# A change to a kernel

A Trainium2 kernel in Tile. Each change is traced through the code before it is run; then its result is given, and at the end why.

## The inputs

From the reference program:

~~~python
D_MODEL = 1024
BATCH = 1
SEQ = 256
DEPTH = 1
HEAD_DIM = 64
N_HEADS_A = 8
N_KV_A = 2
GQA_GROUP = N_HEADS_A // N_KV_A
N_HEADS_B = 8
WIDTH_A = N_HEADS_A * HEAD_DIM
WIDTH_B = N_HEADS_B * HEAD_DIM
KV_WIDTH_A = N_KV_A * HEAD_DIM
IN_WIDTH = WIDTH_A + 2 * KV_WIDTH_A + 3 * WIDTH_B
D_FF = 2816
CONV_WIDTH = 3
GRID_W = 64
ROPE_THETA = 10000.0
ROPE_AXIS_DIM = HEAD_DIM // 2
Q_BLOCK = 128
DIL_BLOCK = 64
DILATED_PATTERNS = ((128, 1), (512, 4), (2048, 16))
NORM_EPS = 1e-6
NEG_INF = -1e30
DEPTH_2 = 2
CTX_LEN = 256
ATT_HEADS = 8
ATT_HEAD_DIM = 64
ATT_QK_DIM = ATT_HEADS * 2 * ATT_HEAD_DIM
ATT_V_DIM = ATT_HEADS * 2 * ATT_HEAD_DIM
ROPE_BASE = 10000.0
ROPE_PAIRS = ATT_HEAD_DIM // 4
SSD_D_INNER = 2 * D_MODEL
SSD_HEAD_DIM = 64
SSD_HEADS = SSD_D_INNER // SSD_HEAD_DIM
SSD_GROUPS = 8
SSD_STATE = 128
SSD_CONV = 5
SSD_CHUNK = 128
SSD_CONV_DIM = SSD_D_INNER + 2 * SSD_GROUPS * SSD_STATE
D_FF_2 = 4 * D_MODEL
N_BRANCH = 2
N_MOD = 6
_drawn_inputs = setup_inputs
def setup_inputs(seed=0):
    out = dict(first_inputs(seed))
    for name, value in second_inputs(seed + 1).items():
        if name != "x":
            out[name + "_2"] = value
    return out
def setup_inputs(seed=0):
    import zlib
    import numpy as np
    out = dict(_drawn_inputs(seed))
    spreads = {}
    factors = {'conv_b': 4.52,
     'norm_mix_g_2': 4.553,
     'conv_b_2': 8.0,
     'ssd_d_2': 8.0,
     'ssd_norm_g_2': 7.683,
     'lambda_q1_2': 4.79,
     'lambda_k1_2': 8.0,
     'lambda_q2_2': 8.0,
     'lambda_k2_2': 8.0,
     'attn_subln_g_2': 8.0}
    for name, (base, spread) in spreads.items():
        noise = np.random.default_rng([zlib.crc32(name.encode()), seed]).standard_normal(out[name].shape)
        drawn = base * np.exp(spread * noise) if base else spread * noise
        out[name] = __import__('jax').numpy.asarray(drawn.astype(out[name].dtype))
    for name, factor in factors.items():
        out[name] = (out[name] * factor).astype(out[name].dtype)
    return out
~~~

## The kernel

This version passes the check below. Parts that the changes do not touch are left out, as marked.

~~~python
# ... lines 1 to 5 stand in the diff
import concourse.tile as tile
from concourse import mybir
from concourse.bass_utils import run_bass_kernel_spmd
F32 = mybir.dt.float32
F32R = mybir.dt.float32r
I32 = mybir.dt.int32
# ... lines 12 to 17 stand in the diff
SEGS = (slice(256, 512), slice(0, 256))
EPS = 1e-6
ADD, SUB, MUL, MIN, MAX = ALU.add, ALU.subtract, ALU.mult, ALU.min, ALU.max
B1_W = {"n1": 8, "n2": 8, "cb": 44, "cw": 132, "qag": 64, "kag": 64, "qbc": 1, "kbc": 1}
B1_O, _o = {}, 0
# ... lines 23 to 36 left out
VEC_N = _o
# ... lines 38 to 43 left out
def bmid(ap, n):
    p, w = ap.shape
    return ap.rearrange("p (o w) -> p o w", o=1).broadcast_to([p, n, w])
def blast(ap, n):
# ... lines 48 to 54 stand in the diff
     [[("ao", 0)], [("ao", 1)], [("o", 2)], [("o", 3)], [], [], [], []]),
)
class Stream:
    def __init__(self, gen):
# ... lines 59 to 64 left out
class Build:
    def __init__(self, tc, aps, es, stop=None):
        self.tc, self.nc, self.a, self.es, self.stop = tc, tc.nc, aps, es, stop
        self.pin = False
    def pool(self, name, bufs=1, space=None, reuse=None, side=None):
        kw = {} if side is None else {"side": side}
        if space is not None:
            kw["space"] = space
        if reuse:
            kw["reuse_waits"] = reuse
        return self.tc.tile_pool(name=name, bufs=bufs, **kw)
    def wload(self, src, nk=8, cols=256):
        nc = self.nc
        raw = self.wraw.tile([P, 8, 256], F32, tag="raw", name="raw")
        nc.sync.dma_start(raw[:, :nk, :cols], src)
        w = []
        for c in range(0, cols, 128):
            hi = self.whl.tile([P, 8, 128], F32R, tag="whi", name="whi")
            lo = self.whl.tile([P, 8, 128], F32R, tag="wlo", name="wlo")
            r = raw[:, :nk, c:c + 128]
            h = hi[:, :nk, :]
            nc.scalar.copy(h, r)
            nc.vector.tensor_tensor(out=lo[:, :nk, :], in0=r, in1=h.bitcast(F32), op=SUB)
            w.append((hi, lo))
        return w
    def wloadB(self, src, pool, bufs):
        nc = self.nc
        raw = self.wraw.tile([P, 8, 256], F32, tag="raw", name="raw")
        nc.sync.dma_start(raw, src)
        hi = pool.tile([P, 8, 256], F32R, tag="whB", name="whB", bufs=bufs)
        lo = pool.tile([P, 8, 256], F32R, tag="wlB", name="wlB", bufs=bufs)
        for c in range(0, 256, 128):
            r, h = raw[:, :, c:c + 128], hi[:, :, c:c + 128]
            nc.scalar.copy(h, r)
            nc.vector.tensor_tensor(out=lo[:, :, c:c + 128], in0=r, in1=h.bitcast(F32), op=SUB)
        return hi, lo
    def mmA_g(self, out, w, m, x, tok, nk=8, k0=0, start=True, stop=True):
        whi, wlo = w[m]
        xhi, xlo = x
        for k in range(nk):
            a, b = whi[:, k, :], wlo[:, k, :]
            xh, xl = xhi(k0 + k, tok), xlo(k0 + k, tok)
# ... lines 107 to 110 left out
    def mmA(self, *args, **kw):
        for _ in self.mmA_g(*args, **kw):
            pass
# ... lines 114 to 117 left out
        for _ in self.mmH_g(*args, **kw):
            pass
    def mmB_g(self, out, w, x, tok, ks=range(8), start=True):
        whi, wlo = w
        xhi, xlo = x
        kw = dict(skip_group_check=len(ks) < 8)
        for k in ks:
            xh, xl = xhi(k, tok), xlo(k, tok)
            self.mmul(out, xh, whi[:, k, :], start=start and k == 0, stop=False, **kw)
            self.mmul(out, xh, wlo[:, k, :], start=False, stop=False, **kw)
            self.mmul(out, xl, whi[:, k, :], start=False, stop=k == 7, **kw)
            yield 3 * 256
    def mmB(self, *args, **kw):
        for _ in self.mmB_g(*args, **kw):
            pass
    def split(self, hi, lo, src):
        nc = self.nc
        nc.scalar.copy(hi, src)
        nc.vector.tensor_tensor(out=lo, in0=src, in1=hi.bitcast(F32), op=SUB)
    def rsqrt(self, v, pool, n, tag="nw"):
        nc = self.nc
        p = v.shape[0]
        ti = pool.tile([p, n], F32, tag=tag + "t", name="nwt")
        y = pool.tile([p, n], F32, tag=tag + "y", name="nwy")
        nc.vector.tensor_scalar(out=ti.bitcast(I32), in0=v.bitcast(I32), scalar1=1, scalar2=None,
                                op0=ALU.arith_shift_right)
        nc.vector.tensor_scalar(out=y.bitcast(I32), in0=ti.bitcast(I32), scalar1=-1.0,
                                scalar2=float(0x5F3759DF), op0=MUL, op1=ADD)
        for _ in range(3):
            nc.vector.tensor_tensor(out=ti, in0=y, in1=y, op=MUL)
            nc.vector.scalar_tensor_tensor(out=ti, in0=ti, scalar=-0.5, in1=v, op0=MUL, op1=MUL)
            nc.vector.scalar_tensor_tensor(out=y, in0=ti, scalar=1.5, in1=y, op0=ADD, op1=MUL)
        return y
    def fnorm(self, src, kts, n, dim, pool):
        nc = self.nc
        pool = self.cp
        acc = pool.tile([P, n], F32, tag="sqa", name="sqa")
        for i, k in enumerate(kts):
            if i == 0:
                nc.scalar.activation(out=acc, in_=src(k), func=AF.Square)
            else:
# ... lines 159 to 172 stand in the diff
        y = pool.tile([P, nt], F32, tag=f"nty{nt}", name="nty")
        nc.vector.tensor_scalar(out=ti.bitcast(I32), in0=v.bitcast(I32), scalar1=1, scalar2=None,
                                op0=ALU.arith_shift_right)
        nc.vector.tensor_scalar(out=y.bitcast(I32), in0=ti.bitcast(I32), scalar1=-1.0,
                                scalar2=float(0x5F3759DF), op0=MUL, op1=ADD)
        for c in (-3.0, -12.0, -768.0):
            for t in range(nt):
                o = slice(t, t + 1)
                nc.vector.tensor_scalar(out=ti[:, o], in0=y[:, o], scalar1=y[:, o], scalar2=v[:, o], op0=MUL, op1=MUL)
            for t in range(nt):
                o = slice(t, t + 1)
                nc.vector.scalar_tensor_tensor(out=y[:, o], in0=ti[:, o], scalar=c, in1=y[:, o], op0=ADD, op1=MUL)
        dg = pool.tile([P, n], F32, tag=f"ndg{nt}", name="ndg")
        pr = self.psC.tile([P, 512], F32, tag="C", name="psr")
        for t in range(nt):
            o = slice(t * P, (t + 1) * P)
            nc.vector.tensor_scalar(out=dg[:, o], in0=self.con("ident"), scalar1=y[:, t:t + 1], scalar2=-1.0 / 8192,
                                    op0=MUL, op1=MUL)
            self.mmul(pr[:, o], self.one1, dg[:, o], start=True, stop=True)
        return pr[:, :n]
# ... lines 193 to 195 left out
    def v1(self, k, i=0, n=None):
        o = B1_O[k] + i
        return self.vb1[:, o:o + (B1_W[k] if n is None else n)]
# ... lines 199 to 201 left out
    def setup(self):
        nc, a, es = self.nc, self.a, self.es
        cp = self.cp = es.enter_context(self.pool("const"))
        self.wraw = es.enter_context(self.pool("wraw", 3))
        self.hp = es.enter_context(self.pool("hp"))
        self.dr = es.enter_context(self.pool("dr", space=DRAM))
        self.mm = es.enter_context(self.pool("mm", 3, space=PSUM))
        self.psA = es.enter_context(self.pool("psA", 2, space=PSUM))
        self.psB = es.enter_context(self.pool("psB", 1, space=PSUM))
        self.psC = es.enter_context(self.pool("psC", 1, space=PSUM))
        self.psD = es.enter_context(self.pool("psD", 1, space=PSUM))
        self.cons = cp.tile([P, CON_N], F32, name="cons")
        self.vecs = cp.tile([P, VEC_N], F32, name="vecs")
        self.one1 = cp.tile([P, P], F32, name="one1")
        nc.vector.memset(self.one1, 1.0)
    def hview(self, hi, lo):
        return (lambda k, t: hi[:, k, t], lambda k, t: lo[:, k, t])
    def transpose(self, out, in_):
        n = in_.shape[0]
        i = self.nc.tensor.transpose(out, in_, self.con("ident")[:n, :n])
        if self.pin:
            self.tc.keep_in_program_order(i)
    def mmul(self, *args, **kw):
        i = self.nc.tensor.matmul(*args, **kw)
        if self.pin:
            self.tc.keep_in_program_order(i)
# ... lines 228 to 234 stand in the diff
        nc.scalar.activation(out=th, in_=cT, func=AF.Tanh, scale=0.5)
        ch = wk.tile([P, 16], F32, name="chalf")
        nc.vector.tensor_scalar(out=ch, in0=cT, scalar1=0.5, scalar2=None, op0=MUL)
        nc.vector.scalar_tensor_tensor(
            out=cs[:, :, 0:2], in0=th.rearrange("p (k r) -> p k r", r=2), scalar=1.0,
            in1=ch.rearrange("p (k r) -> p k r", r=2), op0=ADD, op1=MUL)
        self.mod = [cp.tile([P, 48, 2], F32, name=f"mod{l}") for l in range(2)]
    def ada(self, l, j, pool):
        for _ in self.ada_g(l, j, pool, (self.psD, "D")):
            pass
    def ada_g(self, l, j, pool, psum, pend=None):
        nc = self.nc
        ps = psum[0].tile([P, 512], F32, tag=psum[1], name="psada")
        for i in range(2):
            raw = pool.tile([P, 8, 256], F32, tag="araw", name="araw", bufs=2)
            nc.sync.dma_start(raw, self.a["ada"][l, 2 * j + i])
            for kk in range(2):
                for q in range(4):
                    self.mmul(ps[32 * q:32 * q + 32, i * 256:(i + 1) * 256], self.cs[:, 2 * q + kk, :],
                                     raw[:, 2 * q + kk, :], start=kk == 0, stop=kk == 1,
                                     skip_group_check=True)
                yield 1024
        sb = pool.tile([P, 512], F32, tag="adasb", name="adasb")
        nc.scalar.copy(sb, ps)
        def later():
            pt = psum[0].tile([P, 512], F32, tag=psum[1], name="psadat")
            for i in range(4):
                self.transpose(pt[:, i * 128:(i + 1) * 128], sb[:, i * 128:(i + 1) * 128])
            m = self.mod[l][:, 4 * j:4 * j + 4, :]
            nc.vector.tensor_reduce(
                out=m, in_=pt.rearrange("p (t q r) -> p t r q", t=4, q=4)[:, :, 0:2, :], axis=AX.X, op=ADD)
            nc.vector.tensor_tensor(out=m, in0=m, in1=blast(self.vec(f"adab{l}", 4 * j, 4), 2), op=ADD)
        if pend is None:
            later()
        else:
            pend.append(later)
    def modcoef(self, l, which, g, col):
        nc = self.nc
        t = self.cp.tile([P, 8], F32, tag=f"A{which}{col}", name="Acoef")
        nc.vector.scalar_tensor_tensor(out=t, in0=self.mod[l][:, which * 8:which * 8 + 8, col], scalar=1.0,
                                       in1=g, op0=ADD, op1=MUL)
        return t
    def block1(self, xl, xc):
        nc, a = self.nc, self.a
        S = 256
# ... lines 280 to 287 stand in the diff
            raw = self.wraw.tile([P, 8, 256], F32, tag="raw", name="raw")
            wkv = [wf.tile([P, 8, 256], F32R, tag=n, name=n, bufs=2) for n in ("whB", "wlB")]
            for q in range(2):
                ks = slice(4 * q, 4 * q + 4)
# ... lines 292 to 334 stand in the diff
                for x in range(2):
                    nc.vector.tensor_tensor(out=gs[:, :, 32 * x:32 * x + 32],
# ... lines 337 to 346 stand in the diff
                    pend.pop(0)()
            def b4(ap, n):
                return ap.rearrange("p t (o d) -> p t o d", o=1).broadcast_to([P, 2, n, ap.shape[2]])
            def h64(ap):
# ... lines 351 to 374 stand in the diff
                        if t == 1 and i == 4:
                            flush()
                        yield n
                return ps
            def turn4(y, dst, scale=None):
                pt = self.mm.tile([P, 512], F32, tag="mm", name="ptq")
                for i in range(2):
                    for t in range(2):
                        self.transpose(pt[:, i * 256 + t * 128:i * 256 + t * 128 + 128], y[:, t, i * 128:(i + 1) * 128])
                p3 = pt.rearrange("p (i t) -> p i t", i=2)
                if scale is None:
                    nc.scalar.copy(dst, p3)
                else:
                    nc.scalar.activation(out=dst, in_=p3, func=AF.Identity, scale=scale)
            ready = set()
            def qk_g(ci, nm, q):
                ps = yield from products(ci)
                ps = ps.rearrange("p (t h d) -> p t h d", t=2, h=4)
                rs = hstat(ps, 4)
                if nm == "qa":
                    y = rope(ps, 4, tabs["q"])
                    nc.vector.tensor_scalar(out=sq8[:, :, 4 * q:4 * q + 4], in0=rs, scalar1=0.125, scalar2=None, op0=MUL)
# ... lines 397 to 403 stand in the diff
                          None if nm == "qa" else self.v1(nm + "c"))
                    ready.add((nm, q))
                pend.append(later)
            def v_g(ci, q):
                ps = yield from products(ci)
                for t in range(2):
                    nc.scalar.activation(out=vB[:, t, q * 256:(q + 1) * 256], in_=ps[:, t * 256:(t + 1) * 256], func=AF.Identity,
                                         scale=rt[:, t:t + 1])
                ready.add(("vb", q))
            def kv():
                p3 = pskv.rearrange("p (t c) -> p t c", t=2)
                for t in range(2):
                    nc.scalar.activation(out=vA[:, t, :], in_=p3[:, t, 128:], func=AF.Identity, scale=rt[:, t:t + 1])
# ... lines 417 to 423 stand in the diff
            mix = {"a": [wk.tile([P, 4, S], F32R, name="m" + n) for n in ("hi", "lo")]}
            sm, o, ss = {}, {}, {}
            for grp in "ab":
                sm[grp] = wk.tile([P, 2, 8], F32, name="sm" + grp)
                o[grp] = wk.tile([P, 2, 8, 64], F32, tag="o", name="o" + grp, bufs=2)
                ss[grp] = wk.tile([P, 2, 2], F32, name="ss" + grp)
            po = {}
            def scores(grp, h):
                j, rows = h // 2, slice(64 * (h % 2), 64 * (h % 2) + 64)
                q_, k_ = (qT["qa"][rows, j, :], qT["ka"][rows, h // 4, :]) if grp == "a" else (qT["qb"][rows, j, :], qT["kb"][rows, j, :])
                ps = self.psA.tile([P, 512], F32, tag="A", name="pss")
# ... lines 435 to 448 stand in the diff
                    src, sc = pr, [1.0, 1.0]
                for t in range(2):
                    nc.scalar.activation(out=pr[:, t, :], in_=src[:, t, :], func=AF.Exp, scale=sc[t],
                                         bias=mx[:, t:t + 1], accum_out=sm[grp][:, t, h:h + 1])
                return pr
            def turn(pr):
                pt = self.psB.tile([P, 512], F32, tag="B", name="ptp")
# ... lines 456 to 462 stand in the diff
                q, hh = h // 4, h % 4
                if hh == 0:
                    po[grp, q] = (self.psC if q == 0 else self.psD).tile([P, 512], F32, tag="CD"[q], name="po")
                ps = po[grp, q]
                for t in range(2):
                    for kt in range(2):
                        v = vA[:, kt, q * 64:(q + 1) * 64] if grp == "a" else vB[:, kt, h * 64:(h + 1) * 64]
                        self.mmul(ps[:, t * 256 + hh * 64:t * 256 + hh * 64 + 64], pT[:, kt, t * 128:(t + 1) * 128], v,
                                  start=kt == 0, stop=kt == 1, skip_group_check=True)
                if hh == 3:
                    hs = slice(4 * q, 4 * q + 4)
                    s = sm[grp][:, :, hs]
# ... lines 475 to 481 stand in the diff
                    v = wk.tile([P, 2], F32, name="mv" + grp)
                    nc.vector.tensor_tensor(out=v, in0=ss[grp][:, :, 0], in1=ss[grp][:, :, 1], op=ADD)
                    nc.vector.tensor_scalar(out=v, in0=v, scalar1=1.0 / 512, scalar2=EPS, op0=MUL, op1=ADD)
                    r = self.rsqrt(v, wk, 2, tag="mr" + grp)
                    og = wk.tile([P, 512], F32, tag="og", name="og")
                    nc.sync.dma_start(og, a["oab"]["ab".index(grp)])
                    for t in range(2):
                        v = o[grp][:, t].rearrange("p h d -> p (h d)")
                        nc.vector.scalar_tensor_tensor(out=v, in0=v, scalar=r[:, t:t + 1], in1=og, op0=MUL, op1=MUL)
            def mixed(grp):
                if grp == "b":
# ... lines 493 to 499 stand in the diff
                                           o[grp][:, t].rearrange("p h d -> p (h d)")[:, (2 * i + m) * 128:(2 * i + m + 1) * 128])
                    self.split(mhi[:, 2 * i:2 * i + 2], mlo[:, 2 * i:2 * i + 2], pt.rearrange("p (m t) -> p m t", m=2))
            wo, pso = {}, {}
            def wout_g(c, half):
                if half == 0:
                    w = self.wloadB(a["w_out"][c], wf, 2)
                    wo[c] = [[v[:, :, m * 128:(m + 1) * 128] for v in w] for m in range(2)]
                    pso[c] = self.mm.tile([P, 512], F32, tag="mm", name="psx")
                for m in range(2):
                    for k in range(4 * half, 4 * half + 4):
                        whi, wlo = wo[c][m]
                        out = pso[c][:, m * 256:(m + 1) * 256]
                        xh, xl_ = [v[:, k - 4 * half, :S] for v in mix["ab"[half]]]
                        self.mmul(out, whi[:, k, :], xh, start=k == 0 and m == 0, stop=False, skip_group_check=True)
# ... lines 514 to 540 stand in the diff
            n, prs, pts = len(units), {}, {}
            steps = B1_STEP
            for i in range(n + 2):
                step = steps[i] * 256
# ... lines 545 to 549 left out
                if i > 1:
                    grp, h = units[i - 2]
                    while grp == "b" and ("vb", h // 4) not in ready:
                        bg.run(1)
                    weigh(grp, h, pts.pop(i - 2))
                bg.run(step)
                if 0 < i <= n:
                    pts[i - 1] = turn(prs.pop(i - 1))
# ... lines 558 to 592 stand in the diff
                for i in range(2):
                    self.mmA(us[i], w, i, hx, tk)
                for i, u in enumerate(us):
                    ci = 2 * m + i
                    y = wk.tile([P, S], F32, tag=f"cy{i}", name="cy", bufs=4)
                    nc.scalar.activation(out=y, in_=u, func=AF.Identity, scale=self.v1("cw", 44 + ci, 1),
                                         bias=self.v1("cb", ci, 1))
                    nc.vector.scalar_tensor_tensor(out=y[:, 1:], in0=u[:, :S - 1], scalar=self.v1("cw", ci, 1),
                                                   in1=y[:, 1:], op0=MUL, op1=ADD)
                    nc.vector.scalar_tensor_tensor(out=y[:, :S - 1], in0=u[:, 1:], scalar=self.v1("cw", 88 + ci, 1),
                                                   in1=y[:, :S - 1], op0=MUL, op1=ADD)
                    ys.append(y)
                nc.scalar.activation(out=ys[0], in_=ys[0], func=AF.Gelu_apprx_tanh)
                nc.vector.tensor_tensor(out=ys[0], in0=ys[0], in1=ys[1], op=MUL)
                self.split(ghi[:, m, :], glo[:, m, :], ys[0])
            gx = self.hview(ghi, glo)
            h0 = self.new_h()
            self.mix_h(0, xc, 1, wk, h0)
            for c in range(4):
                ps = [self.mm.tile([P, 512], F32, tag="mm", name=f"psd{m}") for m in range(2)]
# ... lines 613 to 631 left out
    def mix_h(self, l, x, col, wk, h):
        A = self.modcoef(l, 1, self.vec(f"nmix{l}"), col)
        self.modulated(wk, x, 256 * col, A, lambda k: self.mod[l][:, k, col:col + 1], *h)
    def new_h(self):
        return (self.hp.tile([P, 8, 512], F32R, tag="hhi", name="hhi"), self.hp.tile([P, 8, 512], F32R, tag="hlo", name="hlo"))
    def dt_part(self, l, hx):
        nc, a = self.nc, self.a
        with ExitStack() as es:
            wk = es.enter_context(self.pool("dtw", reuse="tile"))
            w = self.wload(a["w_dt"][l], cols=128)
            ps = self.mm.tile([P, 512], F32, tag="mm", name="psdt")
            self.mmH(ps, w, 0, hx, SEGS)
            T = lambda n: wk.tile([64, 512], F32, name=n)
            v, e, w1, q, dtT = T("dv"), T("de"), T("dw"), T("dq"), T("dtT")
# ... lines 646 to 663 left out
            cp = self.cp
# ... lines 665 to 667 left out
            pt = self.psB.tile([P, 512], F32, tag="B", name="ptdt")
# ... lines 669 to 683 left out
            pt = self.psB.tile([P, 512], F32, tag="B", name="ptcs")
# ... lines 685 to 694 left out
    def attention(self, l, hx, NQ):
# ... lines 696 to 699 left out
        with ExitStack() as es:
# ... lines 701 to 719 left out
                t1 = wk.tile([P, 256], F32, tag="rt", name="rt", bufs=2)
# ... lines 721 to 725 left out
            half = lambda c: slice(64 * c, 64 * c + 64)
            lat, ctx = slice(0, 256), slice(256, 512)
            def v_g(p, t2s):
                if p not in Vs:
                    Vs[p] = (wk.tile([P, 4, 256], F32, tag="V", name="V", bufs=2), self.wloadB(a["w_v"][l, p], wk, 1))
                V, w = Vs[p]
                for t2 in t2s:
                    ps = self.mm.tile([P, 512], F32, tag="mm", name="psv2")
                    for t in range(2):
                        tt = 2 * t2 + t
                        yield from self.mmB_g(ps[:, t * 256:(t + 1) * 256], w, hx, slice(tt * 128, (tt + 1) * 128))
                    nc.scalar.copy(V[:, 2 * t2:2 * t2 + 2, :], ps.rearrange("p (a b) -> p a b", a=2))
            def qk_g(h):
# ... lines 739 to 752 left out
                ps = self.mm.tile([P, 512], F32, tag="mm", name="psk2")
# ... lines 754 to 757 left out
                ps = self.mm.tile([P, 512], F32, tag="mm", name="psq2")
# ... lines 759 to 774 left out
            def scores(h, us):
# ... lines 776 to 782 left out
                pr = []
                for c in range(2):
                    ps = self.psA.tile([P, 512], F32, tag="A", name="pss2")
                    pt_ = wk.tile([P, 512], F32, tag=f"pr{c}", name="pr2", bufs=2)
                    mx = wk.tile([P, 2], F32, tag=f"mx{c}", name="mx2", bufs=2)
# ... lines 788 to 810 left out
                pT = wk.tile([P, 4, 128], F32, tag="pT", name="pT2", bufs=2)
# ... lines 812 to 825 left out
                junk = wk.tile([P, 128], F32, tag="junk", name="junk")
# ... lines 827 to 884 left out
        tq = slice(0, NQ)
# ... lines 886 to 895 left out
            ps = self.mm.tile([P, 512], F32, tag="mm", name="psao")
# ... lines 897 to 902 left out
        tq = slice(0, NQ)
        w = self.wload(self.a["w_" + g][l, c])
        for m in range(2):
            ps = self.mm.tile([P, 512], F32, tag="mm", name="ps" + g)
# ... lines 907 to 912 left out
    def fill_g(self, l, jobs, hx, att, NQ, wk, tags=("th", "th")):
        for job, c in jobs:
# ... lines 915 to 918 left out
    def ssd(self, l, hx, NQ, att):
        nc, a = self.nc, self.a
        lat_only = NQ == 256
        tq = slice(0, NQ)
        self.yd = None if lat_only else self.dr.tile([8, P, 512], F32, tag="yd", name="yd")
        ys = []
        SQ = self.ssq = self.cp.tile([P, 512], F32, tag="ssq", name="ssq")
        with ExitStack() as es:
# ... lines 927 to 948 left out
                ps = self.mm.tile([P, 512], F32, tag="mm", name="psB")
                yield from self.mmA_g(ps, w, 0, hx, slice(0, 512))
                conv(ps, 512, 16 + g, BT)
                ps = self.mm.tile([P, 512], F32, tag="mm", name="psC")
# ... lines 953 to 958 left out
                    ps = self.mm.tile([P, 512], F32, tag="mm", name="psxs")
# ... lines 960 to 966 left out
                    ps = self.mm.tile([P, 512], F32, tag="mm", name="psz")
# ... lines 968 to 1064 left out
                    py = self.psA.tile([P, 512], F32, tag="A", name="psy")
# ... lines 1066 to 1129 left out
            self.pin = False
        return ys
    def ysplit(self, l, kt, hi, lo, y):
        nc = self.nc
        gv = self.vec(f"ssdg{l}", kt, 1)
        nc.scalar.activation(out=hi, in_=y, func=AF.Identity, scale=gv)
        nc.vector.scalar_tensor_tensor(out=lo, in0=y, scalar=gv, in1=hi.bitcast(F32), op0=MUL, op1=SUB)
    def merge_mlp(self, l, hx, ys, NQ, xsrc, es_x, es_op):
        nc, a = self.nc, self.a
        last = l == 1
        tq = slice(0, NQ)
        cols = range(NQ // 256)
        segs = (tq,) if last else SEGS
        xp = es_x.enter_context(self.pool(f"x{l + 1}", reuse="tile", side="right"))
        xs = []
        for col in cols:
            t = xp.tile([P, 8, 256], F32, name=f"x{l}{col}")
            nc.sync.dma_start(t, xsrc[col])
            xs.append(t)
        with ExitStack() as es:
            wk = es.enter_context(self.pool("mg", reuse="tile"))
# ... lines 1151 to 1157 stand in the diff
                for kt in range(8):
                    t = wk.tile([P, 512], F32, tag="yr", name="yr", bufs=3)
                    nc.sync.dma_start(t, self.yd[kt])
                    self.ysplit(l, kt, yh[:, kt, :], yl[:, kt, :], t)
                    ys[kt] = (yh[:, kt, :], yl[:, kt, :])
            yx = (lambda k, t: ys[k][0][:, t], lambda k, t: ys[k][1][:, t])
            for c in range(4):
                ps = [self.mm.tile([P, 512], F32, tag="mm", name="psso") for _ in range(2)]
                for i, kh in enumerate((1, 0)):
                    w = self.wload(a["w_so"][l, c, kh])
                    for m in range(2):
                        self.mmA(ps[m][:, tq], w, m, yx, tq, k0=8 * kh, start=i == 0, stop=i == 1)
                    if l == 0:
                        self.ada(0, 4 + 2 * c + i, wk)
# ... lines 1172 to 1179 left out
            ms = []
# ... lines 1181 to 1185 left out
            mx = (lambda k, t: ms[k][0][:, t], lambda k, t: ms[k][1][:, t])
# ... lines 1187 to 1193 left out
                        ps = self.mm.tile([P, 512], F32, tag="mm", name="pso")
# ... lines 1195 to 1199 left out
        with ExitStack() as es:
            wk = es.enter_context(self.pool("mlp", reuse="tile"))
            h = self.new_h()
            for t in segs:
                col = t.start // 256
                A = self.modcoef(l, 4, self.vec(f"nmlp{l}"), col)
                self.modulated(wk, xs[col], 256 * col, A, lambda k, col=col: self.mod[l][:, 24 + k, col:col + 1], *h)
            hx = self.hview(*h)
# ... lines 1208 to 1212 left out
                        ps = self.mm.tile([P, 512], F32, tag="mm", name="psm1")
# ... lines 1214 to 1229 left out
                        ps = self.mm.tile([P, 512], F32, tag="mm", name="psm2")
# ... lines 1231 to 1249 left out
    def layer(self, l, xs, h, es_x, es_new):
        nc = self.nc
        NQ = 512 if l == 0 else 256
        with ExitStack() as es:
            self.mix_h(l, xs[0], 0, es.enter_context(self.pool("ph", reuse="tile")), h)
        hx = self.hview(*h)
# ... lines 1256 to 1269 left out
    def run(self):
# ... lines 1271 to 1274 left out
        xl = xp.tile([P, 8, 256], F32, name="xl")
        self.vb1 = xp.tile([P, B1_N], F32, name="vb1")
        nc.scalar.dma_start(self.vb1, a["vb1"])
        xc = xp.tile([P, 8, 256], F32, name="xc")
# ... lines 1279 to 1287 left out
        xs, _ = self.layer(1, xs, h, ex1, ex2)
# ... lines 1289 to 1297 left out
def pack_vecs(i):
# ... lines 1299 to 1301 left out
    b1 = np.zeros((P, B1_N), np.float32)
# ... lines 1303 to 1330 left out
def constants():
# ... lines 1332 to 1344 left out
    rope1 = np.concatenate([v[:, ROPE1].reshape(2, P, 64).transpose(1, 0, 2).reshape(P, 128) for v in (c, s_)], 1).astype(np.float32)
# ... lines 1346 to 1376 left out
    d["w_in"] = wtile(i["w_in"][:, cols.reshape(-1)])
    d["oab"] = np.stack([np.broadcast_to(i[n][None], (P, 512)) for n in ("outa_norm_g", "outb_norm_g")])
    d["w_out"] = wtile(i["w_out"])
    wu = i["w_up"].reshape(1024, 2, 22, 128).transpose(0, 2, 1, 3).reshape(1024, 5632)
    d["w_up"] = wtile(wu)
    d["w_down"] = wtile(i["w_down"])
    d["ada"] = np.stack([wtile(i["ada_w_2"][l]) for l in range(2)])
    w = i["w_in_2"]
    L = lambda f: np.stack([f(l) for l in range(2)])
    q, k, v, z, xs, B, C, dt, ga, gs = (w[:, :, a:b] for a, b in (
        (0, 1024), (1024, 2048), (2048, 3072), (3072, 5120), (5120, 7168), (7168, 8192), (8192, 9216),
        (9216, 9280), (9280, 10304), (10304, 11328)))
# ... lines 1389 to 1397 left out
    ks = lambda m: (lambda t: t.reshape(t.shape[0], P, -1, 8, 256).transpose(0, 2, 1, 3, 4))(wtile(m))
# ... lines 1399 to 1415 left out
~~~

## The check

Each version is built for the chip and then run in the instruction-level simulator with its race detector on. The run must end, and the outputs must be finite and agree with the reference within bounds. A version can fail by a data race, a semaphore race, a deadlock, NaN or inf, wrong values, a read of memory that it has not written, or a refusal by the build. The simulator fills memory that was never written with NaN and refuses most reads of bytes that still belong to an earlier tile. Tile gives a tile its slot at its first write; tiles of one tag take their slots in the order in which the code first writes them, while other ready work may be reordered; a deadlock over slots is found when the kernel is built.

## Change 1, to the kernel above

~~~diff
--- before.py
+++ after.py
@@ -1,5 +1,6 @@
 import math
 from contextlib import ExitStack
+from itertools import islice
 import numpy as np
 import concourse.bacc as bacc
 import concourse.bass as bass
@@ -12,6 +13,7 @@
 AF = mybir.ActivationFunctionType
 ALU = mybir.AluOpType
 AX = mybir.AxisListType
+ENG = mybir.EngineType
 PSUM = bass.MemoryType.PSUM
 DRAM = bass.MemoryType.DRAM
 P = 128
@@ -48,7 +50,7 @@
     p, w = ap.shape
     return ap.rearrange("p (w o) -> p w o", o=1).broadcast_to([p, w, n])
 ROPE1 = np.arange(64).reshape(2, 2, 16).transpose(1, 0, 2).reshape(-1)
-B1_STEP = [7] * 12 + [5] * 6
+B1_STEP = [7] * 12 + [3.2] * 6
 PLAN = (
     ([("gs", 0), ("gs", 1), ("gs", 2)], [[("o", 0)], [("o", 1)], [("o", 2)], [("o", 3)], [], [], [], [("gs", 3)]]),
     ([("gs", 0), ("gs", 1), ("gs", 2), ("gs", 3), ("ga", 0), ("ga", 1)],
@@ -159,14 +161,15 @@
                 sq = pool.tile([P, n], F32, tag="sq", name="sq", bufs=2)
                 nc.scalar.activation(out=sq, in_=src(k), func=AF.Square)
                 nc.vector.tensor_tensor(out=acc, in0=acc, in1=sq, op=ADD)
-        return self.rstd(acc, n, dim, pool)
-    def rstd(self, acc, n, dim, pool):
+        return self.rstd([acc], n, dim, pool)
+    def rstd(self, accs, n, dim, pool):
         nc = self.nc
         nt = n // P
         ps = self.psC.tile([P, 512], F32, tag="C", name="psn")
         for t in range(nt):
-            self.mmul(ps[:, t:t + 1], acc[:, t * P:(t + 1) * P], self.one1[:, :1], start=True, stop=True,
-                             skip_group_check=True)
+            for i, acc in enumerate(accs):
+                self.mmul(ps[:, t:t + 1], acc[:, t * P:(t + 1) * P], self.one1[:, :1], start=i == 0, stop=i == len(accs) - 1,
+                          skip_group_check=True)
         v = pool.tile([P, nt], F32, tag=f"nv{nt}", name="nv")
         nc.vector.tensor_scalar(out=v, in0=ps[:, :nt], scalar1=1.0 / dim, scalar2=EPS, op0=MUL, op1=ADD)
         ti = pool.tile([P, nt], F32, tag=f"nti{nt}", name="nti")
@@ -228,7 +231,8 @@
     def ada_start(self, wk):
         nc, a, cp = self.nc, self.a, self.cp
         cT = wk.tile([P, 16], F32, name="cT")
-        nc.scalar.dma_start(cT, a["cc"])
+        nc.sync.dma_start(cT, a["cc"])
+        nc.sync.dma_start(self.vecs, a["vecs"])
         self.cs = cs = cp.tile([P, 8, 32], F32, name="csil")
         nc.vector.memset(cs, 0.0)
         th = wk.tile([P, 16], F32, name="cth")
@@ -280,8 +284,10 @@
         tk = slice(0, S)
         self.pin = True
         with ExitStack() as es:
-            wk = es.enter_context(self.pool("b1", reuse="tile"))
-            wf = es.enter_context(self.pool("wf"))
+            wk = es.enter_context(self.pool("b1", reuse="tile", side="right"))
+            wf = es.enter_context(self.pool("wf", side="right"))
+            ea = es.enter_context(ExitStack())
+            wa = ea.enter_context(self.pool("b1a", reuse="tile"))
             hhi = self.hp.tile([P, 8, 512], F32R, tag="hhi", name="hhi")
             hlo = self.hp.tile([P, 8, 512], F32R, tag="hlo", name="hlo")
             hx = self.hview(hhi, hlo)
@@ -292,43 +298,50 @@
                 nc.sync.dma_start(xl[:, ks, :], a["x"][:, ks, :])
                 nc.sync.dma_start(raw[:, ks, :], a["w_in"][2, :, ks, :])
             acc = self.cp.tile([P, S], F32, tag="sqa", name="sqa")
-            for q in range(2):
-                for k in range(4 * q, 4 * q + 4):
-                    g, h = self.v1("n1", k, 1), hhi[:, k, tk]
-                    nc.scalar.activation(out=h, in_=xl[:, k, :], func=AF.Identity, scale=g)
-                    nc.vector.scalar_tensor_tensor(out=hlo[:, k, tk], in0=xl[:, k, :], scalar=g, in1=h.bitcast(F32),
-                                                   op0=MUL, op1=SUB)
-                ks = slice(4 * q, 4 * q + 4)
-                self.split(wkv[0][:, ks, :], wkv[1][:, ks, :], raw[:, ks, :])
+            def squares(ks):
+                for k in ks:
+                    x = xl[:, k, :]
+                    if k == 0:
+                        nc.vector.tensor_tensor(out=acc, in0=x, in1=x, op=MUL)
+                    else:
+                        sq = self.cp.tile([P, S], F32, tag="sq", name="sq", bufs=2)
+                        nc.vector.tensor_tensor(out=sq, in0=x, in1=x, op=MUL)
+                        nc.vector.tensor_tensor(out=acc, in0=acc, in1=sq, op=ADD)
             pskv = self.mm.tile([P, 512], F32, tag="mm", name="pskv")
-            for q in range(2):
-                for t in range(2):
-                    for _ in self.mmB_g(pskv[:, t * 256:(t + 1) * 256], wkv, hx, slice(t * 128, (t + 1) * 128), range(4 * q, 4 * q + 4), t == 0):
-                        pass
-            for k in range(8):
-                if k == 0:
-                    nc.scalar.activation(out=acc, in_=xl[:, k, :], func=AF.Square)
-                else:
-                    sq = self.cp.tile([P, S], F32, tag="sq", name="sq", bufs=2)
-                    nc.scalar.activation(out=sq, in_=xl[:, k, :], func=AF.Square)
-                    nc.vector.tensor_tensor(out=acc, in0=acc, in1=sq, op=ADD)
+            with self.tc.manual_schedule(engines={ENG.DVE, ENG.Activation}):
+                for q in range(2):
+                    ks = slice(4 * q, 4 * q + 4)
+                    for k in range(4 * q, 4 * q + 4):
+                        g, h = self.v1("n1", k, 1), hhi[:, k, tk]
+                        nc.scalar.activation(out=h, in_=xl[:, k, :], func=AF.Identity, scale=g)
+                        nc.vector.scalar_tensor_tensor(out=hlo[:, k, tk], in0=xl[:, k, :], scalar=g, in1=h.bitcast(F32),
+                                                       op0=MUL, op1=SUB)
+                    if q == 0:
+                        squares(range(4))
+                    self.split(wkv[0][:, ks, :], wkv[1][:, ks, :], raw[:, ks, :])
+                    if q == 1:
+                        squares(range(4, 8))
+                    for t in range(2):
+                        for _ in self.mmB_g(pskv[:, t * 256:(t + 1) * 256], wkv, hx, slice(t * 128, (t + 1) * 128),
+                                            range(4 * q, 4 * q + 4), t == 0):
+                            pass
             pn = self.psC.tile([P, 512], F32, tag="C", name="pst")
             for t in range(2):
                 self.mmul(pn[:, t:t + 1], acc[:, t * 128:(t + 1) * 128], self.one1[:, :1], start=True, stop=True,
                           skip_group_check=True)
-            rv = wk.tile([P, 2], F32, name="rv")
+            rv = wa.tile([P, 2], F32, name="rv")
             nc.vector.tensor_scalar(out=rv, in0=pn[:, :2], scalar1=1.0 / 1024, scalar2=EPS, op0=MUL, op1=ADD)
-            rt = self.rsqrt(rv, wk, 2, tag="rt")
-            rve = wk.tile([P, 2], F32, name="rve")
+            rve = wa.tile([P, 2], F32, name="rve")
             nc.vector.tensor_scalar(out=rve, in0=rv, scalar1=EPS, scalar2=None, op0=MUL)
-            rp = wk.tile([P, 256], F32, name="rp")
-            nc.scalar.dma_start(rp, a["rope1"])
+            rt = self.rsqrt(rv, wa, 2, tag="rt")
+            rp = wa.tile([P, 256], F32, name="rp")
+            w1 = self.wloadB(a["w_in"][0], wf, 2)
+            nc.sync.dma_start(rp, a["rope1"])
             nc.sync.dma_start(self.cons, a["cons"])
-            nc.sync.dma_start(self.vecs, a["vecs"])
             tabs = {}
             for nm, g in (("q", "qag"), ("k", "kag")):
-                gc = wk.tile([P, 2, 64], F32, name="gc" + nm)
-                gs = wk.tile([P, 2, 64], F32, name="gs" + nm)
+                gc = wa.tile([P, 2, 64], F32, name="gc" + nm)
+                gs = wa.tile([P, 2, 64], F32, name="gs" + nm)
                 gv = self.v1(g)
                 nc.vector.tensor_tensor(out=gc, in0=rp[:, :128].rearrange("p (t d) -> p t d", t=2),
                                         in1=bmid(gv, 2), op=MUL)
@@ -337,10 +350,10 @@
                                             in0=rp[:, 128:].rearrange("p (t d) -> p t d", t=2)[:, :, 32 * x:32 * x + 32],
                                             in1=bmid(gv[:, 32 - 32 * x:64 - 32 * x], 2), op=MUL)
                 tabs[nm] = (gc, gs)
-            qT = {nm: wk.tile([P, n, S], F32, name="T" + nm) for nm, n in (("qa", 4), ("qb", 4), ("kb", 4), ("ka", 2))}
-            vA = wk.tile([P, 2, 128], F32, name="vA")
-            vB = wk.tile([P, 2, 512], F32, name="vB")
-            sq8 = wk.tile([P, 2, 8], F32, name="sq8")
+            qT = {nm: wa.tile([P, n, S], F32, name="T" + nm) for nm, n in (("qa", 4), ("qb", 4), ("kb", 4), ("ka", 2))}
+            vA = wa.tile([P, 2, 128], F32, name="vA")
+            vB = wa.tile([P, 2, 512], F32, name="vB")
+            sq8 = wa.tile([P, 2, 8], F32, name="sq8")
             pend = []
             def flush():
                 while pend:
@@ -351,24 +364,24 @@
                 p, t, h = ap.shape
                 return ap.rearrange("p t (h o) -> p t h o", o=1).broadcast_to([p, t, h, 64])
             def hstat(ps, n):
-                sq = wk.tile([P, 2, 4, 64], F32, tag="hsq", name="hsq", bufs=2)[:, :, :n]
+                sq = wa.tile([P, 2, 4, 64], F32, tag="hsq", name="hsq", bufs=2)[:, :, :n]
                 nc.scalar.activation(out=sq, in_=ps, func=AF.Square)
-                ms = wk.tile([P, 2, n], F32, tag=f"hms{n}", name="hms", bufs=2)
+                ms = wa.tile([P, 2, n], F32, tag=f"hms{n}", name="hms", bufs=2)
                 nc.vector.tensor_reduce(out=ms, in_=sq, axis=AX.X, op=ADD)
                 nc.vector.scalar_tensor_tensor(out=ms, in0=ms, scalar=1.0 / 64, in1=blast(rve, n), op0=MUL, op1=ADD)
-                return self.rsqrt(ms.rearrange("p t h -> p (t h)"), wk, 2 * n, tag=f"hn{n}").rearrange("p (t h) -> p t h", t=2)
+                return self.rsqrt(ms.rearrange("p t h -> p (t h)"), wa, 2 * n, tag=f"hn{n}").rearrange("p (t h) -> p t h", t=2)
             def rope(ps, n, tab):
                 gc, gs = tab
-                y = wk.tile([P, 2, 4, 64], F32, tag="hy", name="hy", bufs=2)[:, :, :n]
+                y = wa.tile([P, 2, 4, 64], F32, tag="hy", name="hy", bufs=2)[:, :, :n]
                 nc.vector.tensor_tensor(out=y, in0=ps, in1=b4(gc, n), op=MUL)
-                y2 = wk.tile([P, 2, 4, 64], F32, tag="hy2", name="hy2")[:, :, :n]
+                y2 = wa.tile([P, 2, 4, 64], F32, tag="hy2", name="hy2")[:, :, :n]
                 for x in range(2):
                     nc.vector.tensor_tensor(out=y2[:, :, :, 32 * x:32 * x + 32], in0=ps[:, :, :, 32 - 32 * x:64 - 32 * x],
                                             in1=b4(gs[:, :, 32 * x:32 * x + 32], n), op=MUL)
                 nc.vector.tensor_tensor(out=y, in0=y, in1=y2, op=ADD)
                 return y
             def products(ci):
-                w = self.wloadB(a["w_in"][ci], wf, 2)
+                w = self.wloadB(a["w_in"][ci], wf, 2) if ci else w1
                 ps = self.mm.tile([P, 512], F32, tag="mm", name="psqk")
                 for t in range(2):
                     for i, n in enumerate(self.mmB_g(ps[:, t * 256:(t + 1) * 256], w, hx, slice(t * 128, (t + 1) * 128))):
@@ -397,7 +410,7 @@
                 else:
                     if nm == "qb":
                         nc.vector.tensor_scalar(out=rs, in0=rs, scalar1=0.125, scalar2=None, op0=MUL)
-                    y = wk.tile([P, 2, 4, 64], F32, tag="hy", name="hy", bufs=2)
+                    y = wa.tile([P, 2, 4, 64], F32, tag="hy", name="hy", bufs=2)
                     nc.vector.tensor_tensor(out=y, in0=ps, in1=h64(rs), op=MUL)
                 def later():
                     turn4(y.rearrange("p t h d -> p t (h d)"), qT[nm][:, 2 * q:2 * q + 2, :],
@@ -417,7 +430,7 @@
                 ps = p3[:, :, :128].rearrange("p t (h d) -> p t h d", h=2)
                 rs = hstat(ps, 2)
                 y = rope(ps, 2, tabs["k"])
-                yd = wk.tile([P, 2, 2, 2, 64], F32, tag="hy2", name="yd")
+                yd = wa.tile([P, 2, 2, 2, 64], F32, tag="hy2", name="yd")
                 for i in range(2):
                     nc.vector.tensor_tensor(out=yd[:, :, :, i, :], in0=y, in1=h64(rs), op=MUL)
                 pend.append(lambda: turn4(yd.rearrange("p t b i d -> p t (b i d)"), qT["ka"]))
@@ -435,14 +448,14 @@
                 s3 = ps.rearrange("p (t k) -> p t k", t=2)
                 for t in range(2):
                     self.mmul(s3[:, t, :], q_[:, t * 128:(t + 1) * 128], k_, start=True, stop=True)
-                pr = wk.tile([P, 2, 256], F32, tag="pr", name="pr", bufs=3)
-                mx = wk.tile([P, 2], F32, tag="mx", name="mx", bufs=3)
+                pr = wa.tile([P, 2, 256], F32, tag="pr", name="pr", bufs=3)
+                mx = wa.tile([P, 2], F32, tag="mx", name="mx", bufs=3)
                 if grp == "a":
                     nc.vector.tensor_reduce(out=mx, in_=s3, axis=AX.X, op=MAX, negate=True)
                     nc.vector.tensor_tensor(out=mx, in0=mx, in1=sq8[:, :, h], op=MUL)
                     src, sc = s3, [sq8[:, t, h:h + 1] for t in range(2)]
                 else:
-                    bt = wk.tile([P, 2, 256], F32, tag="bt", name="bt", bufs=2)
+                    bt = wa.tile([P, 2, 256], F32, tag="bt", name="bt", bufs=2)
                     nc.sync.dma_start(bt, a["alibi"][h])
                     nc.vector.tensor_tensor(out=pr, in0=s3, in1=bt, op=ADD)
                     nc.vector.tensor_reduce(out=mx, in_=pr, axis=AX.X, op=MAX, negate=True)
@@ -456,7 +469,7 @@
                 for kt in range(2):
                     for t in range(2):
                         self.transpose(pt[:, kt * 256 + t * 128:kt * 256 + t * 128 + 128], pr[:, t, kt * 128:(kt + 1) * 128])
-                pT = wk.tile([P, 2, 256], F32, tag="pT", name="pT", bufs=2)
+                pT = wa.tile([P, 2, 256], F32, tag="pT", name="pT", bufs=2)
                 nc.scalar.copy(pT, pt.rearrange("p (a b) -> p a b", a=2))
                 return pT
             def weigh(grp, h, pT):
@@ -475,7 +488,7 @@
                     nc.vector.reciprocal(out=s, in_=s)
                     nc.vector.tensor_tensor(out=o[grp][:, :, hs], in0=ps.rearrange("p (t h d) -> p t h d", t=2, h=4), in1=h64(s), op=MUL)
                     for t in range(2):
-                        junk = wk.tile([P, 256], F32, tag="hsq", name="junk", bufs=2)
+                        junk = wk.tile([P, 256], F32, tag="junk", name="junk")
                         nc.scalar.activation(out=junk, in_=o[grp][:, t, hs].rearrange("p h d -> p (h d)"), func=AF.Square,
                                              accum_out=ss[grp][:, t, q:q + 1])
                 if h == 7:
@@ -493,7 +506,7 @@
                     mix["b"] = [self.hp.tile([P, 8, 512], F32R, tag="h" + n, name="m" + n) for n in ("hi", "lo")]
                 mhi, mlo = [v[:, :, :S] for v in mix[grp]]
                 for i in range(2):
-                    pt = self.mm.tile([P, 512], F32, tag="mm", name="ptm")
+                    pt = (self.mm if grp == "a" else self.psA).tile([P, 512], F32, tag="mm" if grp == "a" else "A", name="ptm")
                     for m in range(2):
                         for t in range(2):
                             self.transpose(pt[:, m * 256 + t * 128:m * 256 + t * 128 + 128],
@@ -514,27 +527,19 @@
                         self.mmul(out, whi[:, k, :], xl_, start=False, stop=False, skip_group_check=True)
                         self.mmul(out, wlo[:, k, :], xh, start=False, stop=k == 7, skip_group_check=True)
                         yield 768
-                if half == 1:
-                    nc.vector.tensor_tensor(out=xl[:, 2 * c:2 * c + 2, :], in0=pso[c].rearrange("p (m t) -> p m t", m=2),
-                                            in1=xl[:, 2 * c:2 * c + 2, :], op=ADD)
             def stream():
+                ad = (n for j in range(4) for n in self.ada_g(0, j, wk, (self.mm, "mm"), pend))
                 yield from qk_g(0, "qa", 0)
                 yield from qk_g(1, "qa", 1)
-                yield from qk_g(3, "qb", 0)
-                yield from qk_g(5, "kb", 0)
-                yield from v_g(7, 0)
-                yield from qk_g(4, "qb", 1)
-                yield from qk_g(6, "kb", 1)
-                yield from v_g(8, 1)
-                flush()
-                for j in range(2):
-                    yield from self.ada_g(0, j, wk, (self.mm, "mm"), pend)
+                for job in ((qk_g, 3, "qb", 0), (qk_g, 5, "kb", 0), (v_g, 7, 0), (qk_g, 4, "qb", 1), (qk_g, 6, "kb", 1), (v_g, 8, 1)):
+                    yield from job[0](*job[1:])
+                    yield from islice(ad, 2)
+                yield from ad
                 flush()
                 for c in range(2):
                     yield from wout_g(c, 0)
             bg = Stream(stream())
             kv()
-            nc.sync.dma_start(xc, a["ctx"])
             self.ada_start(wk)
             units = [(g, h) for g in "ab" for h in range(8)]
             need = {("a", 0): [("qa", 0)], ("a", 4): [("qa", 1)], ("b", 0): [("qb", 0), ("kb", 0)], ("b", 4): [("qb", 1), ("kb", 1)]}
@@ -558,35 +563,52 @@
                 if i == 10:
                     mixed("a")
                 bg.run(step)
+            ea.close()
+            self.whl = self.es.enter_context(self.pool("whl", 4, reuse="tile"))
+            w23 = [self.wload(a["w_out"][c]) for c in (2, 3)]
             bg.run(1e9)
             mixed("b")
+            mx = [lambda k, t, i=i: mix["ab"[k // 4]][i][:, k % 4, t] for i in range(2)]
+            ew = self.es.enter_context(ExitStack())
+            wq = ew.enter_context(self.pool("sq2", reuse="tile"))
+            sqs = []
             for c in range(4):
-                if c > 1:
-                    for _ in wout_g(c, 0):
+                if c < 2:
+                    for _ in wout_g(c, 1):
                         pass
-                for _ in wout_g(c, 1):
-                    pass
+                    ps = pso[c]
+                else:
+                    ps = self.mm.tile([P, 512], F32, tag="mm", name="psx")
+                    for m in range(2):
+                        self.mmA(ps[:, m * 256:(m + 1) * 256], w23[c - 2], m, mx, tk)
+                x2 = xl[:, 2 * c:2 * c + 2, :]
+                nc.vector.tensor_tensor(out=x2, in0=ps.rearrange("p (m t) -> p m t", m=2), in1=x2, op=ADD)
+                sq = wq.tile([P, 2, S], F32, tag="sq2", name="sq2", bufs=3)
+                nc.scalar.activation(out=sq, in_=x2, func=AF.Square)
+                sqs.append(sq)
+                if c in (1, 2):
+                    nc.vector.tensor_tensor(out=sqs[0], in0=sqs[0], in1=sq, op=ADD)
         if self.stop == "mix":
             return
-        self.pin = False
-        self.whl = self.es.enter_context(self.pool("whl", 4, reuse="tile"))
+        ups = [self.wload(a["w_up"][m]) for m in range(2)]
+        r = self.rstd([sqs[0][:, 0], sqs[0][:, 1], sqs[3][:, 0], sqs[3][:, 1]], S, 1024, self.cp)
+        ew.close()
         with ExitStack() as es:
             wk = es.enter_context(self.pool("ffn", reuse="tile"))
-            for j in (2, 3):
-                self.ada(0, j, wk)
+            nc.sync.dma_start(xc, a["ctx"])
             hhi = self.hp.tile([P, 8, 512], F32R, tag="hhi", name="hhi")
             hlo = self.hp.tile([P, 8, 512], F32R, tag="hlo", name="hlo")
             hx = self.hview(hhi, hlo)
-            r = self.fnorm(lambda k: xl[:, k, :], range(8), S, 1024, wk)
             for k in range(8):
                 t = wk.tile([P, S], F32, tag="ht", name="ht", bufs=2)
                 nc.vector.scalar_tensor_tensor(out=t, in0=xl[:, k, :], scalar=self.v1("n2", k, 1), in1=r,
                                                op0=MUL, op1=MUL)
                 self.split(hhi[:, k, tk], hlo[:, k, tk], t)
+            self.pin = False
             ghi = wk.tile([P, 22, S], F32R, name="ghi")
             glo = wk.tile([P, 22, S], F32R, name="glo")
             for m in range(22):
-                w = self.wload(a["w_up"][m])
+                w = self.wload(a["w_up"][m]) if m > 1 else ups[m]
                 ps = self.mm.tile([P, 512], F32, tag="mm", name="psu")
                 ys = []
                 us = [ps[:, i * 256:(i + 1) * 256] for i in range(2)]
@@ -1151,7 +1173,7 @@
             thg = wk.tile([P, 8, NQ], F32, name="thg")
             for k in range(8):
                 nc.sync.dma_start(thg[:, k, :], self.gsd[k])
-            r = self.rstd(self.ssq[:, tq], NQ, 2048, wk)
+            r = self.rstd([self.ssq[:, tq]], NQ, 2048, wk)
             if self.yd is not None:
                 yh = self.hp.tile([P, 8, 512], F32R, tag="hhi", name="yh")
                 yl = self.hp.tile([P, 8, 512], F32R, tag="hlo", name="yl")
~~~

### Trace

1. Hunks in order.
- `islice` and `ENG` are added; six entries of `B1_STEP` go from 5 to 3.2.
- `rstd` takes a list and accumulates it in PSUM tag "C".
- `ada_start` loads `cT` and now `vecs` on `nc.sync`.
- `b1` and `wf` move to side right; a new pool `b1a` (`wa`) takes the attention temporaries.
- The opening runs under `manual_schedule`, with squares on VectorE.
- `w1` is loaded early; `junk` gets its own tag.
- `mixed("b")` uses tag "A".
- `ada_g` for j = 0..3 is sliced between jobs.
- `ea.close()`, then `whl` opens early, `w23` loads and `sq2` (3 buffers) appears.
- `ups` is preloaded, `fnorm` becomes `rstd`, and `xc` loads later.

2. Opening block. Is anything read before it is written? `acc` is written at `k == 0` by `in0=x, in1=x`, then added to for k = 1..7. `sq` has two buffers: k=3 reuses the slot of k=1, whose last reader is the add on the same engine, earlier in code order. At q=0 the matmuls cover k 0..3 of `pskv`, with start only for t=0, k=0; at q=1, k=4..7 accumulate. The t=1 half starts with clear bits, because the t=0 start cleared the whole bank, and so it overwrites; the Trainium skill's PSUM page describes this behaviour. The order q=0 t0, t1, q=1 t0, t1 is unchanged. With VectorE and ScalarE in code order, each instruction needs only earlier ones, so no cycle appears. How `manual_schedule` works inside is not printed.

3. `w1` and `wf`. Tags `whB`/`wlB` have two buffers: `wkv` takes one and `w1` the other. `products(0)` takes `w1`; `products(1)` loads into the slot of `wkv`, whose last matmul is already in the code. Settled.

4. `vecs` and `cons`. Who reads `vecs` first? `later` reads `self.vec(f"adab{l}", ...)`. `bg` is a generator first advanced in the loop, after `self.ada_start(wk)`. `kv()` reads `tabs`, which are built with `v1`, and `v1` reads `vb1`. So the write precedes the first printed read. `self.mod` and `self.cs` are also set before that.

5. The sliced `ad`, run by hand. One `ada_g` yields four times.
- After qb0: first half of ada 0, `psada0` open.
- kb0: `psqk` opens, and the flush brings `ptq` of qb0. Live in "mm": `psada0`, `psqk`, `ptq`, which is three of three; the older `psqk` is freed by reads that come earlier.
- After kb0: second half. The copy to `sb` comes only with the next pull.
- After v0: `sb0` copied, `later0` queued, `psada1` half done.
- qb1: flush runs `later0`; live `psada1`, `psqk`, `psadat`.
- After qb1: ada 1 second half. After kb1: `sb1` copied (`sb0` was released by `later0`), pend holds kb1 and `later1`, `psada2` half done.
- v1: flush runs `ptq`, then `psadat`, one after the other through the third slot.
- `yield from ad`: `sb2` copied, ada 3 runs, then the `sb3` copy.

6. Does `adasb` deadlock? It has one buffer; `sb3` needs `sb2` released, which needs the transposes of `later2`, emitted after the `sb3` copy. Only TensorE is pinned, and its order is ada 3 matmuls, `later2`, `later3`. The ada 3 matmuls do not wait for `sb3`, and `later2` needs only `sb2` and a free "mm" slot. ScalarE is no longer under the manual block here, so the copy can be placed after `later2`. No cycle.

7. `mixed("a")` at `i == 10`: "mm" may hold a half-done `psada` and one `psqk`; `ptm` uses the third slot twice in turn. Could `wout_g(c, 0)` run before it and read unwritten `mix["a"]`? It starts after 8·16·768 = 98304 plus 16·1024 = 16384 units. By then the three runs per iteration, each rounded up to whole yields, and the forced start at i=0 give about 93000, and at i=8 nothing is forced, since qb0 and kb0 are ready. It comes well after.

8. `mixed("b")` in psA: two buffers, the `pss` tiles done by then. `pso[0]` and `pso[1]` hold two "mm" slots; c=2's `psx` can take the third.

9. `ea.close()`. Is a `wa` tile used afterwards? Units need `("kb", 1)` and `("vb", 1)` ready, so every `qk_g`, `v_g` and their `later` is already traced. What may remain is ada (`wk`, `cs`), `wout_g` (`wf`) and `mixed("b")` (`o`, `mix` in `wk`/`hp`). `pT` of the last unit is consumed at i=17, inside the loop. `junk` stays in `wk`, with its own tag. `whl` opens with `reuse="tile"`, so it waits on the tiles it overlays.

10. Space. `whl` is 2 tags × 4 × 4 KiB = 32 KiB and `sq2` 6 KiB, 38 KiB where `wa` had about 46 KiB (14 for `qT`, 4 `vB`, 4+4+2 h-temporaries, 6 `pr`, 4 `bt`, 4 `pT`, rest small). `wk` gains 1 KiB of `junk`. The peak hardly grows.

11. Tail. `w23` fills all four slots per tag; `ups` comes after their matmuls, and m=2 after `ups[0]` is read. `mx` picks `mix["ab"[k // 4]][i][:, k % 4, t]`: [128, 256] from either shape, hi for i=0 and lo for i=1. In `psx` the m=1 start clears bits after m=0's eight k are complete; data stays. `sqs`: 0, 1, 2 take three slots; index 3 takes index 1's slot, whose last reader is the c=1 add. `sqs[0]` sums 0+1+2, and `rstd` adds both halves of 0 and 3: eight k in all, dim 1024. Column t=1's start clears bits of the completed column 0, harmless.

12. `r` is in PSUM, so closing `ew` leaves it alone; its use has one PSUM input. `xc` is loaded before `mix_h(0, xc, ...)`. `mod[0]` columns 0..15 come from j=0..3, exactly what `mix_h` reads.

13. Weighing: no fault followed to the end. The riskiest access is `whl` over the closed `wa`, closed by `reuse="tile"` and the readiness loops; next is the single `adasb` slot, closed because only TensorE is pinned. What is left is unseen builder behaviour of `manual_schedule` and of right-side pools. The forecast is that the version will pass.

Verdict before the run: it passes the check (chance of passing: 80 in 100).

### Result

The version passed the check.

## Why change 1 passed

A near version deadlocked:

~~~text
DeadlockException: Deadlock detected!
Tile raw_1747 (needed by I-1748, InstDMACopy from kernel.py::81) is waiting for a slot of tag 'raw' (without tag= or offset=, a tile's tag is its name) of pool 'wraw' (bufs=3); all of that tag's slots are held by raw_1536, raw_1546, raw_1737.
Tile adasb_1442 (needed by I-1443, InstTensorCopy from kernel.py::262) is waiting for a slot of tag 'adasb' (without tag= or offset=, a tile's tag is its name) of pool 'b1' (bufs=1); all of that tag's slots are held by adasb_1390.
[cut]
~~~

From that version to this one:

~~~diff
--- before.py
+++ after.py
@@ -535,9 +535,8 @@
                     yield from job[0](*job[1:])
                     yield from islice(ad, 2)
+                yield from ad
                 flush()
-                yield from wout_g(0, 0)
-                yield from ad
-                yield from wout_g(1, 0)
-                flush()
+                for c in range(2):
+                    yield from wout_g(c, 0)
             bg = Stream(stream())
             kv()
~~~

The place most likely to break is the end of `stream()`, where `adasb` has one buffer and "mm" three. In this version `yield from ad` copies `sb2`, multiplies ada 3, and leaves the `sb3` copy waiting for the `adasb` slot until `later2` transposes `sb2`. `later2` needs an "mm" slot for `psadat`. Only `psada3` must still be held there, so a slot is free: `later2` runs, `sb3` is copied and `psada3` is freed. The `flush()` that runs `later2` stands after `yield from ad` and before both `wout_g` calls, so no `pso` tile is open yet.

The near version ran `wout_g(0, 0)` before `yield from ad` and `wout_g(1, 0)` before the last `flush()`, the one that runs `later2`; its first `flush()` came before `later2` was queued. `pso[0]` and `pso[1]` stay open until their second halves in the tail. With `psada3` they fill all three "mm" slots. `psadat` then waits for `psada3`, which waits for the `sb3` copy, which waits for `later2`. The message shows `adasb_1442` blocked by `adasb_1390`. The "mm" wait is likely in the cut part, and the `raw_1747` wait is likely a later consequence.

The rule, from the message and the code: a held slot is freed only when all accesses to its tile are done, so a reader must not need a slot whose holders all wait for that reader.

On a chip. No chip run of this version is shown, and a pass in the simulator leaves that open.

The trace in hindsight. The forecast was right. Step 6 decided it: it raised the single `adasb` buffer and followed `sb3` to `later2`, which is the real risk. It closed with "a free "mm" slot" without counting the three; the count is `psada3` held, the rest releasable, because the `flush()` that runs `later2` precedes `wout_g`. Step 8 did note that `pso[0]` and `pso[1]` hold two "mm" slots, but did not join that to step 6, and step 13 ranked `whl` first. Recounted: 98304 and 16384 units, 32 KiB for `whl`, 6 KiB for `sq2`, about 46 KiB for `wa`. The pass settles, for the build and simulator, the doubts over `manual_schedule` and right-side pools, which rested on unprinted builder behaviour.

To carry over. When work is reordered in a generator with deferred closures, count the PSUM slots held at the moment the closure runs. A single-buffer tile that only the closure frees deadlocks if long-lived accumulators opened before the closure runs take the last slots and, with TensorE pinned, finish only behind it.
